# A change to a kernel

A Trainium2 kernel in raw Bass. Each change is traced through the code before it is run; then its result is given, and at the end why.

## The inputs

From the reference program:

~~~python
D_MODEL = 1024
BATCH = 1
SEQ = 256
DEPTH = 1
N_MEM = 256
EPS = 1e-6
S5_WIDTH = D_MODEL // 2
S5_GROUP = 16
S5_GROUPS = S5_WIDTH // S5_GROUP
S5_STATE = 64
DT_MIN = 1e-3
DT_MAX = 1e-1
M_WIDTH = D_MODEL // 2
M_HEADS = 4
M_HEAD_DIM = M_WIDTH // M_HEADS
M_CONV = 4
M_CHUNK = 128
X_HEADS = 4
X_HEAD_DIM = D_MODEL // X_HEADS
D_FF = ((8 * D_MODEL // 3 + 255) // 256) * 256
FFN_CONV = 3
IN_WIDTHS = (S5_WIDTH, M_WIDTH, M_WIDTH, M_WIDTH, M_WIDTH, M_HEADS, M_HEADS, 2 * D_MODEL)
IN_WIDTH = sum(IN_WIDTHS)
DEPTH_2 = 2
Q_BLOCK = 128
LN_EPS = 1e-5
RMS_EPS = 1e-5
N_BUCKETS = 32
MAX_DISTANCE = 2048
N_BIAS_COLS = 16
A_HEADS = 4
A_QK = 64
A_V = 128
B_PAIRS = ((128, 1), (512, 4), (2048, 16))
B_HEADS = 4
B_DIM = 64
C_HEADS = 8
C_KV_GROUPS = 2
C_DIM = 64
CMP_LEN = 32
CMP_STRIDE = 16
CMP_HIDDEN = 256
SLC_BLOCK = 64
SLC_TOP_N = 16
SLC_Q_CHUNK = 32
WIN_SIZE = 512
D_HEADS = 8
D_Q_LORA = 384
D_KV_LORA = 256
D_NOPE = 64
D_ROPE = 32
D_V = 64
ROPE_THETA = 10000.0
CONV_W = 3
def setup_inputs(seed=0):
    out = dict(first_inputs(seed))
    for name, value in second_inputs(seed + 1).items():
        if name != "x":
            out[name + "_2"] = value
    return out
def setup_inputs(seed=0):
    import zlib
    import numpy as np
    out = dict(_drawn_inputs(seed))
    spreads = {}
    factors = {'s5_lam_re': 64.0,
     's5_lam_im': 41.72,
     's5_b_re': 60.504,
     's5_b_im': 59.528,
     's5_c_re': 58.384,
     's5_c_im': 59.496,
     's5_log_dt': 43.184,
     's5_b_glu': 8.0,
     'm_conv_b': 8.0,
     'm_b_i': 8.0,
     'm_norm_g': 4.997,
     'b_gate': 8.0,
     'x_norm_g': 8.0,
     'mem_norm_g': 8.0,
     'f_norm_g': 3.629,
     'f_conv_b': 7.372,
     'ev_lambda_2': 3.395,
     'ev_subln_2': 8.0,
     'od_cmp_pe_2': 8.0,
     'od_q_norm_2': 8.0,
     'od_kv_norm_2': 8.0,
     'ffn_conv_b_2': 8.0}
    for name, (base, spread) in spreads.items():
        noise = np.random.default_rng([zlib.crc32(name.encode()), seed]).standard_normal(out[name].shape)
        drawn = base * np.exp(spread * noise) if base else spread * noise
        out[name] = jnp.asarray(drawn.astype(out[name].dtype))
    for name, factor in factors.items():
        out[name] = (out[name] * factor).astype(out[name].dtype)
    return out
~~~

## The kernel

This version passes the check below. Parts that the changes do not touch are left out, as marked.

~~~python
import math
from contextlib import ExitStack, contextmanager
import concourse.bass as bass
from concourse import mybir
F32 = mybir.dt.float32
F32R = mybir.dt.float32r
BF16 = mybir.dt.bfloat16
I32 = mybir.dt.int32
ACT = mybir.ActivationFunctionType
ALU = mybir.AluOpType
AX = mybir.AxisListType
P = 128
SEQ, D, NT, KD = 256, 1024, 2, 8
H4, DH = 4, 128
S5N = 16
# ... lines 16 to 18 left out
RING = 6
RAW = 3
SLOT = 2048
NEG = -1.0e30
RMS_EPS_1, RMS_EPS_2, LN_EPS = 1e-6, 1e-5, 1e-5
ALPHA = 4.0 ** 0.25
LAM_INIT = 0.8 - 0.6 * math.exp(0.0)
NCMP = 15
NCLS = 21
REV = 383
C_ID, C_FLIP, C_TRI, C_ONE, C_MASK, C_HALF, C_ROPE, C_END = 0, 128, 256, 384, 512, 640, 642, 706
VECS = [
# ... lines 31 to 33 left out
    [("s5_lam_re", 16), ("s5_lam_im", 16), ("od_cmp_pe_2", 32), ("f_conv_b", 44)],
    [("f_conv_w01", 88)],
# ... lines 36 to 41 stand in the diff
        self.sem, self.base, self.off = nc_sem, 0, 0
    @property
    def val(self):
        return self.base + self.off
    def add(self, n=1):
        self.off += n
        return self.val
# ... lines 49 to 54 left out
        tok = (count.sem, count.add())
# ... lines 56 to 60 left out
        tok = (self.sem, self.add())
# ... lines 62 to 64 left out
def need(eng, *toks):
    for t in toks:
        if t is not None:
            (eng.eng if isinstance(eng, Engine) else eng).wait_ge(t[0], t[1])
# ... lines 69 to 81 left out
class Kernel:
    def __init__(self, nc, ins, out):
        self.nc, self.I, self.out = nc, ins, out
# ... lines 85 to 89 left out
    def setup(self):
        nc = self.nc
        self.PE = Engine(nc.tensor, self.sem("s_pe"), False)
        self.A = Engine(nc.scalar, self.sem("s_act"), True)
        self.V = Engine(nc.vector, self.sem("s_dve"), True)
        self.G = Engine(nc.gpsimd, self.sem("s_pool"), True)
        self.s_out = Count(self.sem("s_out"))
        self.wfill = [Count(self.sem(f"s_fill{i}")) for i in range(RING)]
        self.wdone = Count(self.sem("s_wdone"))
        self.rows_fill = [Count(self.sem(f"s_rows{i}")) for i in range(2)]
        self.slot = 0
        self.X = self.sb("X", [P, NT, D])[:, :, :]
        self.hT = self.sb("hT", [P, KD, SEQ])[:, :, :]
        self.rowsb = self.sb("rowsb", [P, 2, D])
        self.cst = self.sb("cst", [P, C_END])
# ... lines 105 to 112 left out
        self.ps = self.ctx.enter_context(nc.psum_tensor("ps", [P, 8, 512], F32))
        self.bank_free = [[] for _ in range(8)]
        self.unit_bank = 0
        self.ident = self.cst[:, C_ID:C_ID + P]
# ... lines 117 to 119 left out
    def sm(self, n):
        a = self.small[:, self.smalls:self.smalls + n]
        self.smalls += n
        assert self.smalls <= 1024
        return a
    def place(self, at, *dims):
        n = math.prod(dims)
        assert at + n <= self.arena_cols, (at, n)
        a = self.ar[:, at:at + n]
        names = "abcd"[:len(dims)]
        if len(dims) == 1:
            return a
        return a.rearrange(f"p ({' '.join(names)}) -> p {' '.join(names)}", **dict(zip(names[1:], dims[1:])))
    def col(self, name, i):
        for b, vs in enumerate(VECS):
            r = 0
            for n, k in vs:
                if n == name:
                    return self.vecT[:, b, bass.ds(r + i, 1)] if not isinstance(i, int) else self.vecT[:, b, r + i:r + i + 1]
                r += k
        raise KeyError(name)
    def cols(self, name, n):
        for b, vs in enumerate(VECS):
            r = 0
            for m, k in vs:
                if m == name:
                    return self.vecT[:, b, r:r + n]
# ... lines 147 to 154 stand in the diff
        self.wh = self.sb("w_high", [P, 2, SLOT], F32R)
        self.wl = self.sb("w_low", [P, 2, SLOT], F32R)
        self.hTr = self.sb("hT_parts", [P, 2, KD, SEQ], F32R)[:, :, :, :]
        self.gTr = self.sb("gT_parts", [P, 2, 2, 2, SEQ], F32R)
        self.arena_cols = 26624
        self.ar = self.sb("arena_late", [P, self.arena_cols])
        self.raw_fill = [Count(self.sem(f"s_raw_fill{i}")) for i in range(RAW)]
        self.split = [Count(self.sem(f"s_split{i}")) for i in range(RAW)]
# ... lines 163 to 167 left out
    def fetch(self, entry=None):
        nc, A, V = self.nc, self.A, self.V
        if entry is None:
            if not self.plan:
                return
            entry = self.plan.pop(0)
        dims, parts, split = entry
        r = self.raw_i
        self.raw_i = (r + 1) % RAW
        n = math.prod(dims)
        names = "abcd"[:len(dims)]
        shape = lambda a: a.rearrange(f"p ({' '.join(names)}) -> p {' '.join(names)}", **dict(zip(names[1:], dims[1:])))
        if self.raw_user[r] is not None:
            need(nc.sync, self.raw_user[r])
        elif not isinstance(self.split[r].val, int) or self.split[r].val > 0:
            nc.sync.wait_ge(self.split[r].sem, self.split[r].val)
        for dst, src in parts(shape(self.raw[:, r, 0:n])):
            nc.sync.dma_start(dst, src).then_inc(self.raw_fill[r].sem, 16)
            self.raw_fill[r].add(16)
        fill = (self.raw_fill[r].sem, self.raw_fill[r].val)
        if not split:
            self.fetched.append((r, None, shape(self.raw[:, r, 0:n]), self.raw_fill[r]))
            return
        self.raw_user[r] = None
        s = self.part_i
        self.part_i = 1 - s
        need(A, fill, (self.wdone.sem, self.wdone.val))
        h = n // 2
        for i in range(2):
            c = slice(i * h, (i + 1) * h)
            t = A(nc.scalar.copy(self.wh[:, s, c], self.raw[:, r, c]))
            need(V, t)
            ins = nc.vector.tensor_tensor(self.wl[:, s, c], self.raw[:, r, c], self.wh[:, s, c].bitcast(F32), ALU.subtract)
            V(ins) if i == 0 else V.into(self.split[r], ins)
        self.fetched.append((r, True, (shape(self.wh[:, s, 0:n]), shape(self.wl[:, s, 0:n])), self.split[r]))
    def next_unit(self, entry=None):
        r, split, views, ready = self.fetched.pop(0)
        tok = (ready.sem, ready.val)
# ... lines 206 to 208 left out
    def weight(self, *parts):
        nc, s = self.nc, self.slot
        self.slot = (s + 1) % RING
        if not isinstance(self.wdone.val, int) or self.wdone.val >= RING:
            nc.sync.wait_ge(self.wdone.sem, self.wdone.val - RING + 1)
        for dst, src in parts:
            nc.sync.dma_start(dst, src).then_inc(self.wfill[s].sem, 16)
            self.wfill[s].add(16)
        nc.tensor.wait_ge(self.wfill[s].sem, self.wfill[s].val)
# ... lines 218 to 222 left out
    def unit_done(self, ins):
        ins.then_inc(self.wdone.sem, 1)
        return (self.wdone.sem, self.wdone.add())
    def take_bank(self, b):
        need(self.PE, *self.bank_free[b])
        self.bank_free[b] = []
    def next_bank(self, banks=(4, 5, 6, 7)):
        self.unit_bank = (self.unit_bank + 1) % len(banks)
        return banks[self.unit_bank]
    def project(self, kind, w, c0, xT, evac, k=KD, n=256, banks=(4, 5, 6, 7), src=None, lhs_toks=(), per=None):
        nc = self.nc
        per = per or (SLOT // k if n == 256 else n)
# ... lines 235 to 252 left out
    def project_late(self, kind, xT, evac, n=256, banks=(4, 5, 6, 7), lhs_toks=()):
# ... lines 254 to 257 left out
        per = (views[0] if split else views).shape[2]
# ... lines 259 to 267 left out
        for hh in range(halves):
# ... lines 269 to 271 left out
            for j in range(2):
                for kk in range(k):
                    for q, (w, x) in enumerate(pairs):
                        first, last = kk == 0 and q == 0, kk == k - 1 and q == len(pairs) - 1
# ... lines 276 to 285 left out
    def to(self, dst, eng="V"):
# ... lines 287 to 300 left out
    def rstd(self, ss, n, eps):
        nc = self.nc
        t = self.V(nc.vector.tensor_scalar(ss, ss, 1.0 / n, eps, ALU.mult, ALU.add))
        need(self.A, t)
        t = self.A(nc.scalar.activation(ss, ss, ACT.Sqrt))
        need(self.V, t)
        return self.V(nc.vector.reciprocal(ss, ss))
# ... lines 308 to 314 stand in the diff
            w = min(2, kt - k0)
            for kk in range(w):
                for t in range(NT):
                    mm = nc.tensor.transpose(self.ps[:, b, (2 * kk + t) * P:(2 * kk + t + 1) * P],
                                             src[:, t, (k0 + kk) * P:(k0 + kk + 1) * P], self.ident)
            tok = self.PE(mm)
            if gain is None:
# ... lines 322 to 324 left out
                toks = [t1]
            else:
                for kk in range(w):
                    src_, g = self.ps[:, b, kk * 256:kk * 256 + 256], self.col(gain, k0 + kk)
                    if k0 % 4 == 0:
                        need(self.V, tok)
                        last = self.V(nc.vector.tensor_scalar(dst[:, k0 + kk, :], src_, g, None, ALU.mult))
                    else:
                        need(self.A, tok)
                        last = self.A(nc.scalar.activation(dst[:, k0 + kk, :], src_, ACT.Copy, scale=g))
# ... lines 335 to 343 stand in the diff
            self.take_bank(b)
            for kk in range(2):
                for t in range(NT):
                    mm = nc.tensor.transpose(self.ps[:, b, (2 * kk + t) * P:(2 * kk + t + 1) * P],
                                             src[:, t, (k0 + kk) * P:(k0 + kk + 1) * P], self.ident)
            tok = self.PE(mm)
# ... lines 350 to 356 stand in the diff
            else:
                for kk in range(2):
                    t = A(nc.scalar.activation(hi[:, kk, :], bank[:, kk, :], ACT.Copy, scale=self.col(gain, k0 + kk)))
                need(V, t)
                for kk in range(2):
                    t = V(nc.vector.scalar_tensor_tensor(lo[:, kk, :], bank[:, kk, :], self.col(gain, k0 + kk),
                                                         hi[:, kk, :].bitcast(F32), ALU.mult, ALU.subtract))
# ... lines 364 to 370 stand in the diff
        need(self.V, tok)
# ... lines 372 to 405 stand in the diff
        self.s_mem = self.sem("s_mem")
        self.MEM = self.rowsb[:, :, :]
        nc.sync.dma_start(self.X[:, :, :], I["x"][0].rearrange("(t p) d -> p t d", p=P)).then_inc(self.s_x, 16)
        nc.sync.dma_start(self.cst[:, :], I["cst"]).then_inc(self.s_x, 16)
# ... lines 410 to 412 left out
        flat = {
# ... lines 414 to 418 left out
            "f_conv_w01": I["f_conv_w"][0, 0:2].rearrange("j (m c) -> (j m) c", c=P),
# ... lines 420 to 425 stand in the diff
        n = 0
        self.vec_rows = []
        for b, vs in enumerate(VECS):
            r = 0
            for name, k in vs:
                src = flat[name] if name in flat else I[name][0].rearrange("(m c) -> m c", c=P)
                nc.scalar.dma_start(VR[r:r + k, b, :], src).then_inc(s_vec, 16)
# ... lines 433 to 435 left out
        self.LD = self.place(15360, P)
        ld2 = self.sm(2)
        nc.scalar.dma_start(ld2[0:S5N, :], I["s5_log_dt"][0].rearrange("(n g) -> n g", g=2)).then_inc(s_vec, 16)
# ... lines 439 to 441 left out
        t = self.V(nc.vector.tensor_copy(self.LD[0:S5N, :].rearrange("n (g p) -> n g p", g=2),
                                         bc(ld2[0:S5N, :], 2, [S5N, 2, 64])))
        need(self.PE, (s_vec, n), self.x_tok)
# ... lines 445 to 458 stand in the diff
        self.Bf = [self.place(20480 + i * 512, S5N, 32) for i in range(2)]
        Cn = [self.place(21504 + i * 512, 4, 2, 64) for i in range(2)]
        for b in self.Bf:
            t = self.G(nc.gpsimd.memset(b, 0.0))
# ... lines 463 to 473 left out
        nc, V = self.nc, self.V
# ... lines 475 to 489 left out
        nc, V, PE = self.nc, self.V, self.PE
# ... lines 491 to 514 left out
        for _ in range(2):
# ... lines 516 to 539 left out
        G, g = self.G, nc.gpsimd
# ... lines 541 to 570 left out
        tok = PE(mm)
# ... lines 572 to 585 left out
        tok = PE(mm)
# ... lines 587 to 599 left out
        tok = V(v.scalar_tensor_tensor(t1_, t1_, -1.0, t2, ALU.mult, ALU.subtract))
        self.bank_free[2] = self.bank_free[3] = [tok]
# ... lines 602 to 604 left out
        nc, PE = self.nc, self.PE
# ... lines 606 to 614 left out
    def s5_scan(self, c4, tok):
        nc, V, G = self.nc, self.V, self.G
        v = nc.vector
        W = [self.place(14336 + i * 1024, 4, SEQ) for i in range(6)]
# ... lines 619 to 626 left out
        tok = V(v.tensor_tensor(t1, br, Ti, ALU.mult))
# ... lines 628 to 640 left out
        tok = V(v.tensor_tensor(zr, zr, t1, ALU.subtract))
# ... lines 642 to 647 left out
        nc, V, PE = self.nc, self.V, self.PE
# ... lines 649 to 657 left out
        tok = self.cp_free = PE(mm)
# ... lines 659 to 661 left out
        self.bank_free[b] = [t]
        need(self.A, t)
        return self.A(nc.scalar.activation(yT[:, c4, :], yT[:, c4, :], ACT.Gelu_apprx_tanh))
    def mlstm_gates(self, gif_tok, gif):
        nc, V, A, PE = self.nc, self.V, self.A, self.PE
        v = nc.vector
        bias = self.sm(8)
        s_b = self.sem("s_gate_bias")
        nc.gpsimd.dma_start(bias[:, 0:4], self.I["m_b_i"][0].partition_broadcast(P)).then_inc(s_b, 16)
        nc.gpsimd.dma_start(bias[:, 4:8], self.I["m_b_f"][0].partition_broadcast(P)).then_inc(s_b, 16)
# ... lines 672 to 677 left out
        need(A, (V.sem, V.val))
        A(nc.scalar.activation(e, fx, ACT.Abs))
        A(nc.scalar.activation(e, e, ACT.Exp, scale=-1.0))
# ... lines 681 to 694 left out
        self.bank_free[b] = [t]
# ... lines 696 to 708 left out
        E = self.place(15360, 8, P)
        V(v.tensor_reduce(amax, AR[:, 0:4, :], AX.X, ALU.max))
        t = V(v.tensor_tensor(E, AR, bc(self.cst[:, C_MASK:C_MASK + P], 1, [P, 8, P]), ALU.add))
        self.bank_free[0] = self.bank_free[1] = [t]
# ... lines 713 to 726 left out
        A(nc.scalar.activation(self.em, self.em, ACT.Exp, scale=-1.0))
# ... lines 728 to 730 left out
        self.E = E
        return t
    def mlstm(self, qkp, qk_tok, va, v_tok, o, o_tok, yT):
        nc, V, A, PE = self.nc, self.V, self.A, self.PE
# ... lines 735 to 754 left out
        self.bank_free[2] = [t]
# ... lines 756 to 768 left out
        E = self.E
        S = self.place(14336, 8, P)
# ... lines 771 to 773 left out
        self.bank_free[0] = self.bank_free[1] = [t]
# ... lines 775 to 778 left out
        self.bank_free[4] = self.bank_free[5] = [t2]
# ... lines 780 to 787 left out
        self.bank_free[0] = self.bank_free[1] = [t]
# ... lines 789 to 805 left out
        for g in range(4):
            src = self.ps[:, 4 + g, 0:264].rearrange("p (h d) -> p h d", h=2)[:, :, 0:129]
# ... lines 808 to 810 left out
        for g in range(2):
            n0 = 4 + 2 * g
            src = self.ps[:, g, 0:264].rearrange("p (h d) -> p h d", h=2)[:, :, 0:129]
# ... lines 814 to 816 left out
        den, ss = self.sm(8), self.sm(8)
        need(A, (V.sem, V.val))
# ... lines 819 to 827 left out
        V(v.tensor_tensor(sq, h8, h8, ALU.mult))
        V(v.tensor_reduce(ss, sq, AX.X, ALU.add))
# ... lines 830 to 836 stand in the diff
        sc = [self.place(self.att_at + i * 1024, 1024) for i in range(2)]
        pt = [self.place(self.att_at + 2048 + i * 1024, 1024) for i in range(2)]
        nm, dn = ([self.sm(8) for _ in range(2)] for _ in range(2))
        sc_free, pt_free = [None, None], [None, None]
        for i in range(n + 1):
            if i < n:
                g, p = groups[i], i % 2
                S = self.ps[:, 2 * p:2 * p + 2, :].rearrange("p a n -> p (a n)")
                self.take_bank(2 * p)
                self.take_bank(2 * p + 1)
                need(PE, *g.get("toks", ()))
                for c0, w, lhsTs, rhss in g["qk"]:
                    for kk, (l, r) in enumerate(zip(lhsTs, rhss)):
# ... lines 850 to 855 stand in the diff
                bl = g["blocks"]
                kw = bl[0][1]
                g["pt"] = []
                for b0 in range(0, len(bl), 4):
# ... lines 860 to 862 left out
                    for j in range(m):
                        c0, w = bl[b0 + j]
# ... lines 865 to 871 left out
            if i < n:
# ... lines 873 to 875 left out
                if g["bias"] is not None:
                    for view in g["bias"](S, sc[p]):
                        o_, s_, b_ = view
                        t = V(v.scalar_tensor_tensor(o_, s_, g["scale"], b_, ALU.mult, ALU.add))
                    src, esc = sc[p], 1.0
                else:
                    src, esc = S, g["scale"]
                segs = g["segs"]
                w = segs[0][1]
                tv = V(v.tensor_reduce(nm[p][:, 0:len(segs)], src[:, segs[0][0]:segs[0][0] + w * len(segs)]
                                       .rearrange("p (s w) -> p s w", s=len(segs)), AX.X, ALU.max, negate=True))
                if g.get("clamp"):
                    tv = V(v.tensor_scalar(nm[p][:, 0:len(segs)], nm[p][:, 0:len(segs)], -NEG * 0.1, None, ALU.min))
                if esc != 1.0:
                    tv = V(v.tensor_scalar(nm[p][:, 0:len(segs)], nm[p][:, 0:len(segs)], esc, None, ALU.mult))
                need(A, tv)
                for j, (c0, w) in enumerate(segs):
                    ta = A(nc.scalar.activation(sc[p][:, c0:c0 + w], src[:, c0:c0 + w], ACT.Exp, bias=nm[p][:, j:j + 1],
# ... lines 894 to 899 stand in the diff
                self.take_bank(ob)
                need(PE, *g["pt"])
                for c0, nn, terms in g["pv"]:
                    for kk, (b, r) in enumerate(terms):
                        mm = nc.tensor.matmul(self.ps[:, ob, c0:c0 + nn], pt[p][0:kw, b * P:(b + 1) * P], r,
# ... lines 905 to 911 left out
                need(V, t)
# ... lines 913 to 920 stand in the diff
        self.BTl = self.place(base, NCLS, 256)
        fl = self.place(8192, NCLS, 256)
# ... lines 923 to 925 left out
        s_oh, s_row, s_fl = self.sem("s_oh"), self.sem("s_bias_row"), self.sem("s_flip")
# ... lines 927 to 930 left out
        nc.scalar.dma_start(oh[0:33, :, :], self.I["oh"]).then_inc(s_oh, 16)
        rb = self.I["rel_bias_2"]
        n = 32
        nc.scalar.dma_start(tb[0:32, 0:8], rb[:, 0:8]).then_inc(s_oh, 16)
        nc.scalar.dma_start(tb[0:32, 9:21], rb[:, 4:16]).then_inc(s_oh, 16)
        need(PE, (s_oh, 48))
        cls = ((0, 9), (9, 4), (13, 4), (17, 4))
        for c, (c0, w) in enumerate(cls):
# ... lines 939 to 942 left out
        for c, (c0, w) in enumerate(cls):
# ... lines 944 to 948 left out
        for c, (c0, w) in enumerate(cls):
            nc.sync.dma_start(scr[c0:c0 + w, :], rows[0:w, c, :]).then_inc(s_row, 16)
        need(nc.sync, (s_row, 64))
        for h in range(NCLS):
            if h < 9:
                row = h
            else:
# ... lines 956 to 976 stand in the diff
    def ffn(self, at, w_up, w_down, hT_tok, cols, kind, residual):
        nc, V, A, PE = self.nc, self.V, self.A, self.PE
        v = nc.vector
        down = w_down.rearrange("(k p) n -> p k n", p=P)
        y = [[self.place(at + 1024 * p + 512 * j, 2, SEQ) for j in range(2)] for p in range(2)]
# ... lines 982 to 993 left out
        def unit_before():
            return (self.wdone.sem, self.wdone.val)
        def up(p, j, following):
            _, _, (wh, wl) = self.next_unit(following)
            free, b = self.up_free[2 * p + j], 4 + 2 * p + j
            if not isinstance(free.val, int) or free.val:
                need(PE, (free.sem, free.val))
# ... lines 1001 to 1006 left out
        def conv(i, p, j, done):
            b, free, g = 4 + 2 * p + j, self.up_free[2 * p + j], self.g_done[p]
            need(A, done)
            if not isinstance(g.val, int) or g.val:
                need(A, (g.sem, g.val))
            for m in range(2):
                ta = A(nc.scalar.activation(y[p][j][:, m, :], self.ps[:, b, m * 256:m * 256 + 256], ACT.Identity,
                                            bias=cols("b", halves[j], i * 2 + m), scale=cols(2, halves[j], i * 2 + m)))
            need(V, ta)
            for m in range(2):
                for d, tap in ((1, 1), (2, 0)):
                    ins = v.scalar_tensor_tensor(y[p][j][:, m, d:SEQ], self.ps[:, b, m * 256:m * 256 + 256 - d],
                                                 cols(tap, halves[j], i * 2 + m), y[p][j][:, m, d:SEQ], ALU.mult, ALU.add)
                    tv = V.into(free, ins) if m == 1 and d == 2 else V(ins)
# ... lines 1021 to 1024 left out
        def gate(p, gelu_tok, b_done):
# ... lines 1026 to 1028 left out
            ins = v.tensor_tensor(g32[p], y[p][0], other, ALU.mult)
# ... lines 1030 to 1032 left out
        def down_step(p, following, last=False):
            _, _, (wh, wl) = self.next_unit(following)
            g = self.g_done[p]
            need(PE, (g.sem, g.val))
# ... lines 1037 to 1078 left out
        down_step(1, entry_d(i))
        conv_b(i, 0, b_done)
# ... lines 1081 to 1087 stand in the diff
        for b in range(8):
            self.bank_free[b] = [t]
        return t
    def block1(self):
        nc, I, V, A, PE, G = self.nc, self.I, self.V, self.A, self.PE, self.G
        v = nc.vector
        X, hT = self.X, self.hT
# ... lines 1095 to 1106 left out
        W = self.place(16384, NT, D)
# ... lines 1108 to 1111 left out
        h_toks = self.transpose_all(W, hT, t, gain="mix_norm_g")
# ... lines 1113 to 1118 left out
        u_tok = (A.sem, A.val)
# ... lines 1120 to 1125 left out
        for c in range(2):
            dst = va[:, :, 2 * c:2 * c + 2, 0:P]
# ... lines 1128 to 1167 left out
        p_tok = (A.sem, A.val)
# ... lines 1169 to 1174 left out
        all_a = (A.sem, A.val)
# ... lines 1176 to 1207 left out
            self.project("F", I["w_br_m"][0], u * 512, yM, br_m(u), k=4, lhs_toks=ym_toks)
        for c in range(4):
# ... lines 1210 to 1219 stand in the diff
        for c in range(4):
            self.project_late("F", self.hparts, self.to(qT[:, 2 * c:2 * c + 2, :]), lhs_toks=h_toks)
        qt = (V.sem, V.val)
        groups = []
        for t in range(NT):
# ... lines 1225 to 1227 left out
            for hp in range(2):
                groups.append(dict(
                    toks=[qt, all_a], scale=1 / 16, bias=None,
                    qk=[(j * 256, 256, [qT[:, 2 * (2 * hp + j) + k, t * P:(t + 1) * P] for k in range(2)],
                         [kX[:, 2 * (2 * hp + j) + k, :] for k in range(2)]) for j in range(2)],
                    segs=[(0, 256), (256, 256)], blocks=[(b * P, P) for b in range(4)],
# ... lines 1234 to 1241 stand in the diff
        W, scr = self.place(4096, NT, D), self.place(6144, D)
        t = self.rms_rows(X, W, scr, D, RMS_EPS_1, self.x_done)
        h_toks = self.transpose_parts(W, t, gain="f_norm_g")
        def cols(tap, hf, m):
            name, r = {0: ("f_conv_w01", 0), 1: ("f_conv_w01", 44), 2: ("f_conv_w2", 0), "b": ("f_conv_b", 0)}[tap]
            return self.col(name, m + (hf * FT + r))
# ... lines 1248 to 1259 stand in the diff
            return ((k, per), lambda v: [(v, w.rearrange("(k p) n -> p k n", p=P)[:, :, c0:c0 + per])], split)
        def ffn_first(w_up, kind):
# ... lines 1262 to 1274 left out
        for c0 in (768, 896):
# ... lines 1276 to 1289 left out
        return plan
    def add_to_x(self, c, alpha=None):
# ... lines 1292 to 1302 stand in the diff
        keys = (t + 1) * P
        nk = t + 1
        nh = len(heads)
        def bias(S, sc):
# ... lines 1307 to 1314 left out
        return dict(
            toks=toks, vtoks=[self.bt_done], scale=scale, bias=bias,
# ... lines 1317 to 1320 left out
            pv=[(j * dv, dv, [(j * nk + kt, vrhs(h, kt)) for kt in range(nk)]) for j, h in enumerate(heads)],
            out=out, **kw)
# ... lines 1323 to 1329 stand in the diff
             for i in range(3)]
        y = self.place(14336, NT, 768)
        need(self.G, self.x_toks[0])
        for a in [qa] + [b[0] for b in B]:
            z_tok = self.G(nc.gpsimd.memset(a, 0.0))
# ... lines 1335 to 1357 left out
        toks = [(V.sem, V.val), (A.sem, A.val)]
        groups = []
        lr = [self.sm(4) for _ in range(2)]
        for t in range(NT):
            for mp in range(2):
                def out(ps, ri, t=t, mp=mp):
                    yv = y[:, t, 0:512].rearrange("p (h d) -> p h d", h=4)
# ... lines 1365 to 1369 left out
                    last = V(v.tensor_tensor(tmp, pv, bc(lr[t], 2, [P, 4, P]), ALU.mult))
# ... lines 1371 to 1376 left out
        for t in range(NT):
            keys, nk = (t + 1) * P, t + 1
            step = 2 if t == 0 else 1
            for h0 in range(0, 4, step):
                hh = list(range(h0, h0 + step))
                def bias(S, sc, t=t, hh=hh, keys=keys):
# ... lines 1383 to 1389 left out
                groups.append(dict(
                    toks=toks, vtoks=[self.bt_done], scale=0.125, bias=bias,
# ... lines 1392 to 1398 left out
        t = self.attention(groups)
        sq, ss = self.place(17408, 8, P), self.sm(8)
        for tt in range(NT):
            V(v.tensor_tensor(sq[:, 4 * tt:4 * tt + 4, :], y[:, tt, 0:512].rearrange("p (h d) -> p h d", h=4),
# ... lines 1403 to 1408 stand in the diff
        g_tok = self.load_rows(0, I["ev_subln_2"][0], self.rows_free, n=P)
        need(V, g_tok)
# ... lines 1411 to 1417 stand in the diff
        for c in range(4):
# ... lines 1419 to 1436 stand in the diff
            at[0] += math.prod(dims)
            assert at[0] <= self.bt_at
            return a
        qT, kT, vv = take(2, 4, SEQ), take(2, SEQ), take(NT, 2, P)
        Gt = take(NT, 696)
# ... lines 1442 to 1444 left out
        qf, kf = take(NT, 8, P), take(NT, 8, P)
        vm = take(NT, 512)
        KS = self.place(0, 4, SEQ)
        XS = self.place(1024, 2, 16, 2, NCMP)
        cqn, ckn = self.place(1984, NT, 384), self.place(2752, NT, 256)
# ... lines 1450 to 1456 stand in the diff
        pad_tok = t
        for c, n in ((0, 256), (256, 256), (512, 184)):
            self.project_late("T", self.hparts, self.to(Gt[:, :, c:c + n], "A"), n=n, lhs_toks=h_toks)
        g_tok = (A.sem, A.val)
        t1 = self.rms_rows(Gt[:, :, 24:408], cqn, scr[:, 0:384], 384, RMS_EPS_2, g_tok)
# ... lines 1462 to 1485 left out
        uq_tok = (V.sem, V.val)
# ... lines 1487 to 1493 left out
        vm_tok = (A.sem, A.val)
        need(V, pad_tok, g_tok, uq_tok)
        for tt in range(NT):
# ... lines 1497 to 1556 left out
        self.bank_free[4] = self.bank_free[5] = [kc_tok]
# ... lines 1558 to 1561 left out
        groups = []
        toks = [(V.sem, V.val), (A.sem, A.val), kc_tok]
# ... lines 1564 to 1581 left out
        for t in range(NT):
            n = NCMP if t else 7
            def bias(S, sc, t=t, n=n):
# ... lines 1585 to 1587 left out
            groups.append(dict(
                toks=toks, vtoks=[self.bt_done], scale=0.125, bias=bias, clamp=True,
# ... lines 1590 to 1594 left out
        for br in (1, 2):
            for t in range(NT):
                nh = 8 if t == 0 else 4
                for h0 in range(0, 8, nh):
                    groups.append(self.causal(
# ... lines 1600 to 1602 left out
                        lambda h, kt, br=br: vv[:, kt, br - 1, 64 * (h // 4):64 * (h // 4) + 64], 64,
                        nsa_out(t, br, h0, nh), toks))
        for t in range(NT):
            nh = 8 if t == 0 else 4
            for h0 in range(0, 8, nh):
# ... lines 1608 to 1610 left out
                groups.append(self.causal(
                    t, list(range(h0, h0 + nh)), lambda h: [qfT[:, h, :]], lambda h: [kfT[:, h, :]], 128,
                    [(0, nh, self.BTl[:, 8:9, :])], 96 ** -0.5,
                    lambda h, kt: vm[:, kt, 64 * h:64 * h + 64], 64, out, toks + m_toks + [vm_tok]))
        t = self.attention(groups)
        y_toks = self.transpose_parts(y, t, banks=(4, 5))
        for c in range(4):
            self.project_late("T", self.hparts, self.add_to_x(c, ALPHA), lhs_toks=y_toks)
# ... lines 1619 to 1627 stand in the diff
    with k.ctx:
        k.setup()
# ... lines 1630 to 1663 left out
def kernel(**inputs):
# ... lines 1665 to 1670 left out
    cst, oh = shape_constants()
    for name, a in [(n, inputs[n]) for n in _INS] + [("cst", cst), ("oh", oh)]:
        a = _np.ascontiguousarray(a)
        arrays[f"in_{name}"] = a
        ins[name] = nc.dram_tensor(f"in_{name}", a.shape, _mybir.dt.from_np(a.dtype), kind="ExternalInput").ap()
    ins["scratch"] = nc.dram_tensor("bias_rows", [NCLS + 1, 384], F32).ap()
# ... lines 1677 to 1680 left out
~~~

## The check

Each version is built for the chip and then run in the instruction-level simulator with its race detector on. The run must end, and the outputs must be finite and agree with the reference within bounds. A version can fail by a data race, a semaphore race, a deadlock, NaN or inf, wrong values, a read of memory that it has not written, or a refusal by the build. The simulator fills memory that was never written with NaN and refuses most reads of bytes that still belong to an earlier tile.

## Change 1, to the kernel above

~~~diff
--- before.py
+++ after.py
@@ -36,6 +36,7 @@
     [("f_conv_w2", 44), ("ffn_conv_b_2", 44)],
     [("ffn_conv_w_20", 66)],
     [("ffn_conv_w_21", 66)],
+    [("ln_g_2", 32), ("ln_b_2", 32)],
 ]
 class Count:
     def __init__(self, nc_sem):
@@ -147,8 +148,10 @@
                 r += k
     def late_memory(self):
         nc = self.nc
+        assert self.slot == 0 and RAW == RING - 3
+        need(nc.sync, (self.wdone.sem, self.wdone.val - 3))
         state = [(e.sem, e.val) for e in (self.PE, self.A, self.V, self.G)] + [(self.wdone.sem, self.wdone.val)]
-        for e in (self.PE, self.A, self.V, self.G, nc.sync):
+        for e in (self.PE, self.A, self.V, self.G):
             need(e, *state)
         self.early.close()
         self.raw = self.sb("raw", [P, RAW, SLOT])
@@ -308,7 +311,7 @@
     def transpose_all(self, src, dst, src_tok, gain=None, kt=KD, banks=(4, 5, 6, 7)):
         nc = self.nc
         toks = []
-        need(self.PE, src_tok)
+        need(self.PE, *(src_tok if isinstance(src_tok, list) else [src_tok]))
         for k0 in range(0, kt, 2):
             b = self.next_bank(banks)
             self.take_bank(b)
@@ -335,9 +338,9 @@
                 toks = toks[-1:] + [last]
                 self.bank_free[b] = [last]
         return toks
-    def transpose_parts(self, src, src_tok, gain=None, kt=KD, banks=(4, 5, 6, 7)):
+    def transpose_parts(self, src, src_tok, gain=None, kt=KD, banks=(4, 5, 6, 7), norm=None):
         nc, V, A = self.nc, self.V, self.A
-        need(self.PE, src_tok)
+        need(self.PE, *(src_tok if isinstance(src_tok, list) else [src_tok]))
         need(A, (self.wdone.sem, self.wdone.val))
         for k0 in range(0, kt, 2):
             b = self.next_bank(banks)
@@ -350,7 +353,17 @@
             need(A, tok)
             bank = self.ps[:, b, :].rearrange("p (a n) -> p a n", a=2)
             hi, lo = self.hTr[:, 0, k0:k0 + 2, :], self.hTr[:, 1, k0:k0 + 2, :]
-            if gain is None:
+            if norm is not None:
+                c0 = norm[0] * KD + k0
+                x32 = self.place(norm[1] + k0 * 256, 2, SEQ)
+                need(V, tok)
+                for kk in range(2):
+                    g, b_ = self.col("ln_g_2", c0 + kk), self.col("ln_b_2", c0 + kk)
+                    t = A(nc.scalar.activation(hi[:, kk, :], bank[:, kk, :], ACT.Identity, bias=b_, scale=g))
+                    V(nc.vector.tensor_scalar(x32[:, kk, :], bank[:, kk, :], g, b_, ALU.mult, ALU.add))
+                need(V, t)
+                t = V(nc.vector.tensor_tensor(lo, x32, hi.bitcast(F32), ALU.subtract))
+            elif gain is None:
                 t = A(nc.scalar.copy(hi, bank))
                 need(V, t)
                 t = V(nc.vector.tensor_tensor(lo, bank, hi.bitcast(F32), ALU.subtract))
@@ -364,7 +377,7 @@
             self.bank_free[b] = [t]
         self.hparts = (self.hTr[:, 0], self.hTr[:, 1])
         return [t]
-    def rms_rows(self, src, dst, scratch, n, eps, tok):
+    def rms_rows(self, src, dst, scratch, n, eps, tok, gain_row=None):
         nc = self.nc
         ss = self.sm(NT)
         need(self.A, tok)
@@ -372,34 +385,44 @@
         for t in range(NT):
             ta = self.A(nc.scalar.activation(scratch, src[:, t, :], ACT.Square, accum_out=ss[:, t:t + 1]))
         need(self.V, ta)
-        self.rstd(ss, n, eps)
-        for t in range(NT):
-            tv = self.V(nc.vector.tensor_scalar(dst[:, t, :], src[:, t, :], ss[:, t:t + 1], None, ALU.mult))
-        return tv
+        t = self.rstd(ss, n, eps)
+        if gain_row is not None:
+            return [self.V(nc.vector.scalar_tensor_tensor(dst[:, t, :], src[:, t, :], ss[:, t:t + 1], gain_row, ALU.mult, ALU.mult))
+                    for t in range(NT)][-1:]
+        need(self.A, t)
+        ta = self.A(nc.scalar.activation(dst[:, 0, :], src[:, 0, :], ACT.Copy, scale=ss[:, 0:1]))
+        return [ta, self.V(nc.vector.tensor_scalar(dst[:, 1, :], src[:, 1, :], ss[:, 1:2], None, ALU.mult))]
     def load_rows(self, i, src, tok, n=D):
         s = self.rows_fill[i]
         need(self.nc.gpsimd, tok)
         self.nc.gpsimd.dma_start(self.rowsb[:, i, 0:n], src.partition_broadcast(P)).then_inc(s.sem, 16)
         return (s.sem, s.add(16))
-    def layer_norm(self, l, j, tok):
-        nc, X = self.nc, self.X
-        g_tok = self.load_rows(0, self.I["ln_g_2"][l, j], self.rows_free)
-        b_tok = self.load_rows(1, self.I["ln_b_2"][l, j], self.rows_free)
-        st = self.sm(NT * 12).rearrange("p (t c s) -> p t c s", t=NT, c=2)
-        mv = self.sm(NT * 2).rearrange("p (t s) -> p t s", t=NT)
-        need(self.V, *tok)
+    def row_stats(self, c, xs, per):
+        if c == 0:
+            self.st = self.sm(NT * per * 6).rearrange("p (t c s) -> p t c s", t=NT, c=per)
         for t in range(NT):
-            for c in range(2):
-                self.V(nc.vector.bn_stats(st[:, t, c, :], X[:, t, c * 512:(c + 1) * 512]))
-            self.V(nc.vector.bn_aggr(mv[:, t, :], st[:, t, :, :]))
+            tok = self.V(self.nc.vector.bn_stats(self.st[:, t, c, :], xs[:, t, :]))
+        return tok
+    def layer_norm(self, l, j, last=False):
+        nc, X, V, A = self.nc, self.X, self.V, self.A
+        self.g_tok = self.load_rows(0, self.I["ln_g_2"][l, j], self.rows_free)
+        self.b_tok = self.load_rows(1, self.I["ln_b_2"][l, j], self.rows_free)
+        mv, sh = (self.sm(NT * 2).rearrange("p (t s) -> p t s", t=NT) for _ in range(2))
+        for t in range(NT):
+            V(nc.vector.bn_aggr(mv[:, t, :], self.st[:, t, :, :]))
         self.rstd(mv[:, :, 1], 1.0, LN_EPS)
-        need(self.V, g_tok, b_tok)
+        t = V(nc.vector.scalar_tensor_tensor(sh[:, 0, 0:1], mv[:, 0, 0:1], -1.0, mv[:, 0, 1:2], ALU.mult, ALU.mult))
+        need(A, t)
+        ta = A(nc.scalar.activation(X[:, 0, :], X[:, 0, :], ACT.Identity, bias=sh[:, 0, 0:1], scale=mv[:, 0, 1:2]))
+        tv = V(nc.vector.tensor_scalar(X[:, 1, :], X[:, 1, :], mv[:, 1, 0:1], mv[:, 1, 1:2], ALU.subtract, ALU.mult))
+        return [ta, tv]
+    def affine(self, *toks):
+        nc, X, G = self.nc, self.X, self.G
+        need(G, self.g_tok, self.b_tok, *toks)
         for t in range(NT):
-            self.V(nc.vector.tensor_scalar(X[:, t, :], X[:, t, :], mv[:, t, 0:1], mv[:, t, 1:2], ALU.subtract, ALU.mult))
-            self.V(nc.vector.tensor_tensor(X[:, t, :], X[:, t, :], self.rowsb[:, 0, :], ALU.mult))
-            tv = self.V(nc.vector.tensor_tensor(X[:, t, :], X[:, t, :], self.rowsb[:, 1, :], ALU.add))
-        self.rows_free = tv
-        return tv
+            G(nc.gpsimd.tensor_tensor(X[:, t, :], X[:, t, :], self.rowsb[:, 0, :], ALU.mult))
+            self.x_ready = G(nc.gpsimd.tensor_tensor(X[:, t, :], X[:, t, :], self.rowsb[:, 1, :], ALU.add))
+        self.rows_free = self.x_ready
     def load_constants(self):
         nc, I = self.nc, self.I
         self.s_x = self.sem("s_x")
@@ -420,6 +443,8 @@
             "f_conv_w2": I["f_conv_w"][0, 2].rearrange("(m c) -> m c", c=P),
             "ffn_conv_b_2": I["ffn_conv_b_2"].rearrange("j (m c) -> (j m) c", c=P),
             "ffn_conv_w_20": I["ffn_conv_w_2"][0].rearrange("j (m c) -> (j m) c", c=P),
+            "ln_g_2": I["ln_g_2"].rearrange("l j (m c) -> (l j m) c", c=P),
+            "ln_b_2": I["ln_b_2"].rearrange("l j (m c) -> (l j m) c", c=P),
             "ffn_conv_w_21": I["ffn_conv_w_2"][1].rearrange("j (m c) -> (j m) c", c=P),
         }
         s_vec = self.sem("s_vec")
@@ -445,14 +470,14 @@
         for b, r in enumerate(self.vec_rows):
             nc.tensor.transpose(self.ps[:, b // 4, (b % 4) * P:(b % 4) * P + r], VR[0:r, b, :], self.ident[0:r, 0:r])
         need(self.PE, t)
-        tok = self.PE(nc.tensor.transpose(self.ps[:, 1, 256:256 + S5N], self.LD[0:S5N, :], self.ident[0:S5N, 0:S5N]))
+        tok = self.PE(nc.tensor.transpose(self.ps[:, 1, 384:384 + S5N], self.LD[0:S5N, :], self.ident[0:S5N, 0:S5N]))
         self.logdt = self.sm(S5N)
         need(self.V, tok)
         for b, r in enumerate(self.vec_rows):
             self.V(nc.vector.tensor_copy(self.vecT[:, b, 0:r], self.ps[:, b // 4, (b % 4) * P:(b % 4) * P + r]))
-        self.vec_tok = self.V(nc.vector.tensor_copy(self.logdt, self.ps[:, 1, 256:256 + S5N]))
+        self.vec_tok = self.V(nc.vector.tensor_copy(self.logdt, self.ps[:, 1, 384:384 + S5N]))
         self.bank_free[0] = self.bank_free[1] = [self.vec_tok]
-        self.rows_free = None
+        self.rows_free = self.x_ready = None
     def s5_load(self):
         nc, I = self.nc, self.I
         self.s_s5 = self.sem("s_s5")
@@ -830,7 +855,7 @@
         self.rstd(ss, DH, RMS_EPS_1)
         t = V(v.tensor_tensor(h8, h8, bc(ss, 2, [P, 8, P]), ALU.mult))
         return self.transpose_all(h8.rearrange("p (c h) d -> p c (h d)", c=2), yT, t, gain="m_norm_g", kt=4)
-    def attention(self, groups):
+    def attention(self, groups, filler=None):
         nc, V, A, PE = self.nc, self.V, self.A, self.PE
         v = nc.vector
         n = len(groups)
@@ -850,6 +875,7 @@
                         mm = nc.tensor.matmul(S[:, c0:c0 + w], l, r, start=kk == 0, stop=kk == len(lhsTs) - 1)
                 t = PE(mm)
                 g["qk_done"] = t
+            copy = filler() if filler else None
             if i >= 1:
                 g, p = groups[i - 1], (i - 1) % 2
                 need(PE, g["exp"])
@@ -894,6 +920,9 @@
                                                 scale=esc, accum_out=dn[p][:, j:j + 1]))
                 self.bank_free[2 * p] = self.bank_free[2 * p + 1] = [ta, tv]
                 g["exp"] = ta
+            if copy:
+                copy()
+                copy = filler()
             if i >= 1:
                 g, p = groups[i - 1], (i - 1) % 2
                 ob = 6 + p
@@ -913,8 +942,10 @@
                 last = g["out"](self.ps[:, ob, :], dn[p][:, 0:ns])
                 self.bank_free[ob] = [last]
                 g["done"] = last
+            if copy:
+                copy()
         return last
-    def bias_tiles(self):
+    def bias_rows(self):
         nc, V, PE = self.nc, self.V, self.PE
         v = nc.vector
         base = self.bt_at
@@ -956,21 +987,25 @@
                 hh, c = divmod(h - 9, 3)
                 row = 9 + 4 * c + hh
             nc.sync.dma_start(fl[:, h, :], bass.AP(tensor=scr.tensor, offset=row * 384, ap=[[1, P], [1, 256]])).then_inc(s_fl, 16)
-        need(PE, (s_fl, 16 * NCLS))
-        f2, b2 = fl.rearrange("p h j -> p (h j)"), self.BTl.rearrange("p h j -> p (h j)")
-        need(V, (s_row, 64), (s_oh, 48))
-        c0 = 0
-        while c0 < NCLS * 256:
-            w = min(512, NCLS * 256 - c0)
-            b = self.next_bank()
-            self.take_bank(b)
-            t = PE(nc.tensor.matmul(self.ps[:, b, 0:w], self.cst[:, C_FLIP:C_FLIP + P], f2[:, c0:c0 + w], start=True, stop=True))
-            need(V, t)
-            t = V(v.tensor_copy(b2[:, c0:c0 + w], self.ps[:, b, 0:w]))
-            self.bank_free[b] = [t]
-            c0 += w
-        self.bt_done = t
-        return t
+        self.fl, self.fl_toks, self.flipped = fl, [(s_fl, 16 * NCLS)], 0
+        self.row_toks = [(s_row, 64), (s_oh, 48)]
+    def flip(self, banks=(5,)):
+        nc, V, PE = self.nc, self.V, self.PE
+        f2, b2 = self.fl.rearrange("p h j -> p (h j)"), self.BTl.rearrange("p h j -> p (h j)")
+        c0 = 512 * self.flipped
+        if c0 >= NCLS * 256:
+            return
+        self.flipped += 1
+        w = min(512, NCLS * 256 - c0)
+        b = self.next_bank(banks)
+        self.take_bank(b)
+        need(PE, *self.fl_toks)
+        t = PE(nc.tensor.matmul(self.ps[:, b, 0:w], self.cst[:, C_FLIP:C_FLIP + P], f2[:, c0:c0 + w], start=True, stop=True))
+        def copy():
+            need(V, t, *self.row_toks)
+            self.bt_done = V(nc.vector.tensor_copy(b2[:, c0:c0 + w], self.ps[:, b, 0:w]))
+            self.bank_free[b] = [self.bt_done]
+        return copy
     def up_entry(self, w_up, hf, i):
         up = w_up.rearrange("(k p) (b c) -> p k b c", p=P, c=256)
         return ((KD, 256), lambda v: [(v, up[:, :, bass.ds(i + hf * FI, 1), :].rearrange("p k b c -> p k (b c)"))], True)
@@ -1081,7 +1116,7 @@
         gate(0, gelu(0, conv_tok), b_done)
         down_step(0, None, last=True)
         t = (self.wdone.sem, self.wdone.val)
-        need(V, t)
+        need(V, t, self.x_ready)
         for tt in range(NT):
             for hf in range(2):
                 t = V(residual(self.X[:, tt, hf * 512:(hf + 1) * 512], self.ps[:, 2 * tt + hf, :]))
@@ -1210,10 +1245,11 @@
             self.project("T", I["w_out"][0], c * 256, M, self.add_to_x(c), lhs_toks=[self.m_tok])
         self.late_memory()
         self.plan = self.late_plan()
-        self.fetch()
         self.att_at, self.bt_at = 0, self.arena_cols - NCLS * 256
         W, scr = self.place(4096, NT, D), self.place(6144, D)
         t = self.rms_rows(X, W, scr, D, RMS_EPS_1, self.x_done)
+        self.fetch()
+        self.bias_rows()
         h_toks = self.transpose_parts(W, t, gain="x_norm_g")
         qT = self.place(4096, 8, SEQ)
         y = self.place(6144, NT, D)
@@ -1234,8 +1270,9 @@
                     pv=[(j * 256, 256, [(2 * j + kt, vX[:, kt, (2 * hp + j) * 256:(2 * hp + j + 1) * 256]) for kt in range(2)])
                         for j in range(2)],
                     out=lambda ps, ri, out=out, hp=hp: out(ps, ri, hp=hp)))
-        t = kx_free = self.attention(groups)
-        self.bias_tiles()
+        t = kx_free = self.attention(groups, filler=self.flip)
+        self.flip()()
+        assert self.flip() is None
         y_toks = self.transpose_parts(y, t, banks=(4, 5))
         for c in range(4):
             self.project_late("T", self.hparts, self.add_to_x(c), lhs_toks=y_toks)
@@ -1248,12 +1285,9 @@
         t = self.ffn(0, I["f_w_up"][0], I["f_w_down"][0], h_toks, cols, 1,
                      lambda x, ps: v.tensor_tensor(x, x, ps, ALU.add))
         g_tok = self.load_rows(0, I["final_norm_g"], kx_free)
-        t = self.rms_rows(X, X, self.place(6144, D), D, RMS_EPS_1, t)
         need(V, g_tok)
-        for tt in range(NT):
-            t = V(v.tensor_tensor(X[:, tt, :], X[:, tt, :], self.rowsb[:, 0, :], ALU.mult))
-        self.rows_free = t
-        self.x_toks = [t]
+        self.x_toks = self.rms_rows(X, X, self.place(6144, D), D, RMS_EPS_1, t, gain_row=self.rowsb[:, 0, :])
+        self.rows_free = self.x_toks[0]
     def late_plan(self):
         I = self.I
         def unit(w, c0, k=KD, per=256, split=True):
@@ -1292,11 +1326,12 @@
         nc, V = self.nc, self.V
         def f(hh, bank, tok):
             xs = self.X[:, :, c * 256:(c + 1) * 256]
-            need(V, tok)
+            need(V, tok, self.x_ready)
             if alpha is None:
                 self.x_done = V(nc.vector.tensor_tensor(xs, xs, bank, ALU.add))
             else:
                 self.x_done = V(nc.vector.scalar_tensor_tensor(xs, xs, alpha, bank, ALU.mult, ALU.add))
+                self.row_stats(c, xs, 4)
             return self.x_done
         return f
     def causal(self, t, heads, q, k, kp, bt, scale, vrhs, dv, out, toks, **kw):
@@ -1323,7 +1358,7 @@
     def even_layer(self):
         nc, I, V, A, PE = self.nc, self.I, self.V, self.A, self.PE
         v = nc.vector
-        h_toks = self.transpose_parts(self.X, self.x_toks[0])
+        h_toks = self.transpose_parts(self.X, self.x_toks)
         qa, ka = self.place(4096, 8, SEQ), self.place(6144, 4, SEQ)
         va = self.place(7168, NT, 512)
         B = [[self.place(8192 + i * 2048, 4, SEQ), self.place(9216 + i * 2048, 2, SEQ), self.place(9728 + i * 2048, 2, SEQ)]
@@ -1403,6 +1438,7 @@
                               y[:, tt, 0:512].rearrange("p (h d) -> p h d", h=4), ALU.mult))
         V(v.tensor_reduce(ss, sq, AX.X, ALU.add))
         self.rstd(ss, P, RMS_EPS_2)
+        V(v.tensor_scalar(ss, ss, 1.0 - LAM_INIT, None, ALU.mult))
         for tt in range(NT):
             yv = y[:, tt, 0:512].rearrange("p (h d) -> p h d", h=4)
             t = V(v.tensor_tensor(yv, yv, bc(ss[:, 4 * tt:4 * tt + 4], 2, [P, 4, P]), ALU.mult))
@@ -1411,7 +1447,6 @@
         gain = bc(self.rowsb[:, 0, 0:P], 1, [P, 4, P])
         for tt in range(NT):
             yv = y[:, tt, 0:512].rearrange("p (h d) -> p h d", h=4)
-            V(v.tensor_scalar(yv, yv, 1.0 - LAM_INIT, None, ALU.mult))
             t = V(v.tensor_tensor(yv, yv, gain, ALU.mult))
         self.rows_free = t
         y_toks = self.transpose_parts(y, t, kt=6, banks=(4, 5))
@@ -1419,18 +1454,21 @@
             self.project_late("T", self.hparts, self.add_to_x(c, ALPHA), lhs_toks=y_toks)
         self.layer_tail(0)
     def layer_tail(self, l):
-        I, v = self.I, self.nc.vector
-        t = self.layer_norm(l, 0, [self.x_done])
-        h_toks = self.transpose_parts(self.X, t)
+        I, v, PE = self.I, self.nc.vector, self.PE
+        h_toks = self.transpose_parts(self.X, self.layer_norm(l, 0), norm=(2 * l, 3072))
+        self.affine((PE.sem, PE.val))
         def cols(tap, hf, m):
             return self.col("ffn_conv_b_2", m + l * FT) if tap == "b" else self.col(f"ffn_conv_w_2{l}", m + tap * FT)
         t = self.ffn(0, I["ffn_w_up_2"][l], I["ffn_w_down_2"][l], h_toks, cols, 2,
                      lambda x, ps: v.scalar_tensor_tensor(x, x, ALPHA, ps, ALU.mult, ALU.add))
-        self.x_toks = [self.layer_norm(l, 1, [t])]
+        for c in range(2):
+            self.row_stats(c, self.X[:, :, c * 512:(c + 1) * 512], 2)
+        self.x_toks = self.layer_norm(l, 1)
     def odd_layer(self):
         nc, I, V, A, PE, G = self.nc, self.I, self.V, self.A, self.PE, self.G
         v = nc.vector
-        h_toks = self.transpose_parts(self.X, self.x_toks[0])
+        h_toks = self.transpose_parts(self.X, self.x_toks, norm=(1, 0))
+        self.affine((PE.sem, PE.val))
         at = [4096]
         def take(*dims):
             a = self.place(at[0], *dims)
@@ -1450,7 +1488,6 @@
         scr = self.place(3264, 384)
         rt = [self.place(3648 + 128 * i, 8, 16) for i in range(2)]
         kr = self.place(3904, 32)
-        need(G, self.x_toks[0])
         G(nc.gpsimd.memset(qT, 0.0))
         for a in (qf, kf):
             t = G(nc.gpsimd.memset(a[:, :, :, 96:128], 0.0))
@@ -1619,9 +1656,13 @@
         self.layer_tail(1)
     def store(self):
         nc = self.nc
-        need(nc.sync, *self.x_toks)
-        nc.sync.dma_start(self.out[0].rearrange("(t p) d -> p t d", p=P), self.X[:, :, :]).then_inc(self.s_out.sem, 16)
-        self.s_out.add(16)
+        for t, E, e in ((0, self.V, nc.vector), (1, self.G, nc.gpsimd)):
+            x = self.X[:, t, :]
+            need(E, self.g_tok, self.b_tok, *self.x_toks)
+            E(e.tensor_tensor(x, x, self.rowsb[:, 0, :], ALU.mult))
+            need(nc.sync, E(e.tensor_tensor(x, x, self.rowsb[:, 1, :], ALU.add)))
+            nc.sync.dma_start(self.out[0, t * P:(t + 1) * P, :], x).then_inc(self.s_out.sem, 16)
+            self.s_out.add(16)
         nc.sync.wait_ge(self.s_out.sem, self.s_out.val)
 def program(nc, ins, out):
     k = Kernel(nc, ins, out)
~~~

### Trace

1. Hunks in order.
- VECS gains a 64-row entry.
- `late_memory`: sync waits only for `wdone.val - 3`, and leaves the all-state wait.
- `transpose_all` and `transpose_parts` accept token lists. The second gains `norm`, with scratch `x32`.
- `rms_rows` splits its last step between A and V, or applies `gain_row`; it returns a list.
- `row_stats`, `layer_norm` and `affine` divide the norm over V, A and G.
- `load_constants`: two sources, and log-dt moves to bank 1 columns 384..399.
- `attention` gains `filler`; `bias_tiles` becomes `bias_rows` and `flip` (bank 5, `BTl`).
- `ffn`, `add_to_x`: wait on `x_ready`; `add_to_x` takes statistics.
- `block1`: order of `fetch` and `bias_rows`. Even layer: 1-LAM_INIT folded into `ss`. Odd layer: norm applied late, G's wait removed. `store`: affine plus two DMAs.

2. Does the new vector entry collide in PSUM? Log-dt formerly sat at bank 1 column 256, which fits six entries (indices 0..5). The seventh has index 6, so bank 1, columns 256..319 for 64 rows. Log-dt at 384..399 is clear. Rows: `l j (m c) -> (l j m) c` gives 2*2*8 = 32 each. The sizes of VR and `vecT` are left out. `col("ln_g_2", c0+kk)` reaches index 31 at most (norm index 2, c0 up to 22 in fact). Closed as far as printed.

3. May sync overwrite early memory too soon? The assert puts the last six units in slots 0..5 in order. `wdone >= val-3` means the units in slots 0..2 have finished, and the Trainium skill states that matmuls complete in program order. `raw` holds 3 slots, so the scheme is right if `raw` lies on the first half of the old ring. The early allocation is left out, and so is the unit count behind `self.slot == 0`.

The other sync writes in this span are the `fl` DMAs, at arena 8192..13567. They follow `need(nc.sync, (s_row, 64))`. Those row DMAs carry rows that V or A produced after waiting for the whole state. The producer wait on sync is in left-out lines 944-948, but nothing printed breaks it.

4. Does the earlier `bias_rows` trample live arena data? W is 4096..6143, scr 6144..7167, then qT 4096..6143 and y 6144..8191; attention scratch is 0..4095. `fl` is 8192..13567 and `BTl` starts at 26624-5376 = 21248. These are disjoint. The addresses of `oh`, `tb` and `rows` are left out. The waits `*self.row_toks` before copying into `BTl` cover a row DMA still reading there.

5. Filler count: 21*256 = 5376 columns need 11 chunks, the last 256 wide. Cross attention has NT*2 = 4 groups, so i = 0..4 and two calls a trip give 10. `self.flip()()` is the eleventh and the assert sees None.

Trip 0: the matmul writes bank 5 after the scores; V copies after the softmax; the second flip takes bank 5 with that token; the last `copy()` closes it. Trips 2 and 4 follow the same path. Trip 4 has no scores, but its flips run.

6. Could probability transposes take bank 5 between a flip and its copy? `take_bank` empties `bank_free[5]`, so such a transpose would not wait. The choice is in left-out lines 860-862. Scores use 0..3 and outputs 6..7. Cross groups have four blocks, so one transpose batch a group. A choice by `b0` would give one fixed bank; a rotating `next_bank` over 4 and 5 would be dangerous, since `flip` resets `unit_bank` to 0. The printed lines do not decide this, and no failure follows from them.

7. Can the fillers deadlock? Every wait names a token emitted earlier in the trace: `fl_toks` before attention, bank 5 from the preceding copy, V's copy from the preceding matmul. The engines run their own streams in that same order, so no cycle appears.

8. `rms_rows`: A waits for the reciprocal token before using `ss` as scale. Row 0 comes from A and row 1 from V, and both tokens go out. The printed consumers pass the list to `transpose_parts` or `transpose_all`, which unpack it. With `gain_row`, `need(V, g_tok)` precedes the call and a one-element list returns; `self.x_toks[0]` is valid for G and `rows_free`.

9. Layer norm: in `add_to_x`, c = 0 allocates `st` and c = 0..3 fill four groups of 256 per row tile; `layer_tail` fills two of 512. V's `bn_aggr` follows on V. Then sh = -mean*rstd, A waits for it, and A gives X*rstd + sh, equal to V's form. Small columns grow from 28 to 56 or 32 a norm, 64 in total; the total against 1024 cannot be formed.

10. `transpose_parts` with norm: `x32` takes 512 columns per k0 = 0, 2, 4, 6. In the tail that is 3072..5119, over old `pt` and query data. V waits for the transpose token, which follows all earlier PE reads. In the odd layer it is 0..2047; later A writes `cqn` from 1984 after project evacuations, which follow PE, which waits for the returned V token. `lo` is written after A's token, and A had waited on `wdone`. Indices 0, 1, 2 for the three uses match l*2+j.

11. A and V both read one PSUM bank here: `nc.scalar.activation(hi[:, kk, :], bank[:, kk, :]` and `V(nc.vector.tensor_scalar(x32[:, kk, :], bank[:, kk, :]`. V waits only for PE's `tok`, so the reads may overlap. The Trainium skill (PSUM) says that on silicon even two reads by different engines on one bank and quadrant raise a collision. As a memory race there is no write: the bank is rewritten only after `bank_free[b] = [t]`, where V's last token follows both reads. Whether the simulator counts read against read is not shown. This remains the main doubt.

12. `affine`: G waits for both row DMAs and PE's count after the X transposes, which themselves waited for A and V. The inputs are fp32 in SBUF, legal for GpSimd. V's later X updates wait on `x_ready`, so the residual sees the affine value. Row reloads wait on `rows_free`, the same token. In the odd layer the removed `need(G, self.x_toks[0])` is covered: G's affine waited for PE, and PE waited for x_toks; the memsets come behind it on G.

13. Even scaling: `ss` times 0.8 before y*ss*gain is the same product. `store`: V handles row 0 and G row 1, each waiting for `x_toks` and both rows; sync waits for each result. Two increments give 32, the value finally awaited.

14. Weighing: arithmetic, counts, banks and tokens close wherever printed. The riskiest new access is the paired A and V read of a transpose bank; data ordering closes through `self.bank_free[b] = [t]`, leaving only a possible read-read bank conflict. Second is bank 5 against the unseen probability-transpose choice. Neither is certain, so the forecast is a pass with moderate confidence.

Verdict before the run: it passes the check (chance of passing: 66 in 100).

### Result

The version failed with a data race.

~~~text
PsumBankConflict: PSUM bank conflict (core 0): Activation READ(ps) and the earlier DVE READ(ps) both use PSUM bank 5, partitions 0-31, and nothing orders them: the earlier instruction is DVE instruction #706 and engine Activation is only synchronized with DVE instructions through #705.
Prior Instruction I-6834 : DVE TensorScalarPtr wait:S[s_pe]>=115 out=[dt.float32@arena_late_set+3072:[[26624, 128], [1, 256]]] in=[dt.float32@ps_set+2560:[[4096, 128], [1, 256]], dt.float32@vecT_set+768:[[896, 128], [1, 1]], dt.float32@vecT_set+800:[[896, 128], [1, 1]]] op0=AluOpType.mult reverse0=False op1=AluOpType.add reverse1=False apply_transpose=False is_tensor_scalar_addr=False is_scalar_tensor_tensor=False is_tensor_tensor_scan=False negate_second_output=False  update:S[s_dve]++1
Current Instruction I-6832 : ACT Activation wait:S[s_pe]>=115 out=[dt.float32r@hT_parts_set:[[4096, 128], [1, 256]]] in=[dt.float32@ps_set+2560:[[4096, 128], [1, 256]], dt.float32@vecT_set+800:[[896, 128], [1, 1]], dt.float32@vecT_set+768:[[896, 128], [1, 1]], 0] func=ActivationFunctionType.Identity  update:S[s_act]++1
~~~

## Trying a fix

Step 11 found it: `PsumBankConflict` names Activation instruction I-6832 and DVE instruction I-6834 reading bank 5, each waiting only for `s_pe` >= 115. The repair puts DVE's two bank reads after both Activation reads, as the `gain` branch already does.

~~~diff
--- before.py
+++ after.py
@@ -357,10 +357,11 @@
                 c0 = norm[0] * KD + k0
                 x32 = self.place(norm[1] + k0 * 256, 2, SEQ)
-                need(V, tok)
                 for kk in range(2):
                     g, b_ = self.col("ln_g_2", c0 + kk), self.col("ln_b_2", c0 + kk)
                     t = A(nc.scalar.activation(hi[:, kk, :], bank[:, kk, :], ACT.Identity, bias=b_, scale=g))
+                need(V, tok, t)
+                for kk in range(2):
+                    g, b_ = self.col("ln_g_2", c0 + kk), self.col("ln_b_2", c0 + kk)
                     V(nc.vector.tensor_scalar(x32[:, kk, :], bank[:, kk, :], g, b_, ALU.mult, ALU.add))
-                need(V, t)
                 t = V(nc.vector.tensor_tensor(lo, x32, hi.bitcast(F32), ALU.subtract))
             elif gain is None:
~~~

V now waits for A's second activation, so both engines' reads of the bank are ordered, and PE still reuses the bank only after V's subtraction. A waits for nothing from V inside the branch, so no cycle arises. Space and values are unchanged. The remaining risk is a fault hidden behind this one in the odd layer's late norm, `affine` or `store`; their printed waits close, which leaves a pass likely. Chance of passing: 86 in 100.

The patched version passed the check.

The run confirms that with `need(V, tok, t)` ahead of both DVE reads no conflict is left and the whole check passes; the patched version was not run on a chip. The patch cures the fault. It gives up the overlap of A's and V's reads within one bank, while work on different banks may still overlap. Making A wait for V's reads would order the same pair.

## Why change 1 failed

The rule that decides the case comes from the Trainium skill's PSUM page and the checker alike: two engines may not use one bank and quadrant unordered, reads included. Before the change, `need(V, t)` stood between the two engines' reads in each branch.

A chip is exposed to the same fault (not run here): the PSUM page measures overlapping ScalarE and VectorE reads raising `PSUM_COLLISION`, mostly with wrong data, and the shared wait on one semaphore lets these two run together.

The trace in hindsight. Step 11 quoted the right two reads and cited the rule that read against read collides. It then treated the absence of a write as reassuring and left the checker's view open. Step 14 ranked this as "only a possible read-read bank conflict" and forecast a pass.

The rule needs no write. The question left was whether any wait orders the reads, and step 11 had already answered it with "V waits only for PE's `tok`".

`self.bank_free[b] = [t]` protects only the bank's next writer. Step 14 was right that it closes the data ordering; the error was to let that outweigh two reads that no wait orders.

Step 6's bank 5 doubt stands on lines that the repair leaves alone, and the patched version passed; nothing follows from it for the chip.

To carry over. When a change makes two of TensorE, ScalarE and VectorE access the same quadrant of a PSUM bank, reads included, look for a wait, or a chain of waits, that orders the two accesses themselves. For two reads, a shared wait on TensorE, or a token guarding the next write to the bank, does not order them.
